# A change to a kernel

A Trainium2 kernel in raw Bass. Each change is traced through the code before it is run; then its result is given, and at the end why.

## The inputs

From the reference program:

~~~python
D_MODEL = 1024
BATCH = 1
SEQ = 256
DEPTH = 1
GRID_W = 64
CTX_LEN = 256
D_MIX = D_MODEL
D_FOURIER = D_MIX // 4
FOURIER_GROUPS = 4
D_FG = D_FOURIER // FOURIER_GROUPS
HEAD_DIM = 64
NA_HEADS = (D_MIX // 2) // HEAD_DIM
D_NA = NA_HEADS * HEAD_DIM
D_CONV = D_MIX - D_FOURIER - D_NA
CONV_WIDTH = 3
D_IN_PROJ = D_FOURIER + 3 * D_NA + 3 * D_CONV
NA_KH = 8
NA_KW = 16
NA_QB = 16
NA_KB = 32
N_GROUPS = 4
EXPERTS_PER_GROUP = 8
N_EXPERTS = N_GROUPS * EXPERTS_PER_GROUP
TOP_K = 2
D_EXPERT = 512
EPS = 1e-6
NEG_INF = -1e30
DEPTH_2 = 4
N_HEADS = D_MODEL // HEAD_DIM
SWA_KV_HEADS = max(1, N_HEADS // 8)
N_MIXERS = 3
SB_BLOCK = 128
MOBA_BLOCK = 256
MOBA_TOPK = 3
MOBA_QCHUNK = 16
SWA_WINDOW = 128
ROPE_THETA = 10000.0
D_FF = -(-8 * D_MODEL // (3 * 256)) * 256
_drawn_inputs = setup_inputs
def setup_inputs(seed=0):
    out = dict(first_inputs(seed))
    for name, value in second_inputs(seed + 1).items():
        if name != "x":
            out[name + "_2"] = value
    return out
def setup_inputs(seed=0):
    import zlib
    import numpy as np
    out = dict(_drawn_inputs(seed))
    spreads = {}
    factors = {'norm2': 2.68,
     'rpb': 8.0,
     'b_rg': 8.0,
     'b_re': 5.396,
     'norm_gain_2': 4.065,
     'moba_qk_gain_2': 8.0,
     'swa_qk_gain_2': 8.0,
     'swa_sinks_2': 200.0}
    for name, (base, spread) in spreads.items():
        noise = np.random.default_rng([zlib.crc32(name.encode()), seed]).standard_normal(out[name].shape)
        drawn = base * np.exp(spread * noise) if base else spread * noise
        out[name] = __import__('jax').numpy.asarray(drawn.astype(out[name].dtype))
    for name, factor in factors.items():
        out[name] = (out[name] * factor).astype(out[name].dtype)
    return out
~~~

## The kernel

This version passes the check below. Parts that the changes do not touch are left out, as marked.

~~~python
from contextlib import ExitStack
import numpy as np
import concourse.bass as bass
from concourse import mybir
F32 = mybir.dt.float32
F32R = mybir.dt.float32r
ALU = mybir.AluOpType
ACT = mybir.ActivationFunctionType
AX = mybir.AxisListType
P = 128
D = 1024
KT = D // P
T = 256
# ... lines 14 to 27 left out
FT = DFF // P
GU = FT // 2
MODS = 6 * KT
RING = 3
SLOT = 4096
# ... lines 33 to 57 left out
PHASES = (
    [("ada_head", N_HEAD - 1, SLOT), ("mix", 2, SLOT), ("na", 3 * NA_PAIRS, SLOT), ("out_0", 2, SLOT), ("moe", 3 * E // 2, SLOT)]
    + [ph for i in range(LAYERS) for ph in
       (*((("kv", 1, 3 * KT * P), ("qs", 2, SLOT)) if KINDS[i] == "swa" else ((f"v_{i}", 2, SLOT), (f"qk_{i}", PAIRS // 2, SLOT))),
        (f"out_{i + 1}", 2, SLOT), (f"gu_{i}", GU, SLOT), (f"down_{i}", KT, FT * P))]
)
FIRST = {}
_at = 0
for _name, _n, _ in PHASES:
    FIRST[_name] = _at
    _at += _n
def build(nc, ins, out):
    layers = range(LAYERS)
    ctx = ExitStack()
    with ctx:
        offset = {}
        def sb(name, shape):
            offset[name] = -(-nc.sbuf_base // 32) * 32
            return ctx.enter_context(nc.sbuf_tensor(name, shape, F32))
        def as_parts(name, shape):
            return nc.alloc_sbuf_tensor_at(name + "_parts", shape, F32R, offset=offset[name])
        def sem(name):
            return ctx.enter_context(nc.semaphore(name))
# ... lines 81 to 86 left out
        xsq = sb("xsq", [P, KT, T])
        xn = sb("xn", [P, KT, T])
        hT = sb("hT", [P, KT, T])
        rinv = sb("rinv", [P, T])
        mixT = sb("mixT", [P, KT, T])
        work = sb("work", [P, 3, 4 * 2 * T])
        gact = [sb(f"gact{s}", [P, 2, T]) for s in range(RING)]
# ... lines 94 to 113 left out
        bank = [ctx.enter_context(nc.psum_tensor(f"bank{i}", [P, 512], F32)) for i in range(8)]
# ... lines 115 to 136 left out
        def split_views(ring, xsq, xn, hT, mixT, work, qk, qn, qr, vv):
            v = {"xsq": xsq, "hT": hT}
            v["whi"] = [(xn if f < 2 else mixT)[:, 4 * (f % 2):4 * (f % 2) + 4, :].rearrange("p a (b n) -> p (a b) n", n=P) for f in range(4)]
            v["whd"] = [b[:, 0:P * (hi - lo)] for b, lo, hi in zip(
                (flat(mixT)[:, 0:4 * T], flat(mixT)[:, 4 * T:], flat(vv), flat(work)[:, FT * T:]), parts, parts[1:])]
            v["hid_hi"] = [b[:, :].rearrange("p (t n) -> p t n", t=2) for b in (qk, qn, qr)] + [
                b[:, 2 * c:2 * c + 2, :] for b in (xn, hT) for c in range(4)]
            v["hid"] = flat(work)[:, 0:FT * T].rearrange("p (f t) -> p f t", f=FT)
            v["w_gu"] = lambda n, f: ring[n % RING][:, :].rearrange("p (k n) -> p k n", k=KT)[:, :, f * P:(f + 1) * P]
            v["w_piece"] = lambda n, f: ring[n % RING][:, f * KT * P:(f + 1) * KT * P]
            v["w_down"] = lambda n, f: ring[n % RING][:, parts[f] * P:parts[f + 1] * P]
            return v
        full = split_views(ring, xsq, xn, hT, mixT, work, qk, qn, qr, vv)
        part = split_views([as_parts(f"ring{s}", [P, SLOT]) for s in range(RING)],
# ... lines 151 to 156 stand in the diff
                    nc.alloc_sbuf_tensor_at("w_out_hi1", [P, KT, P], F32R, offset=offset["gact0"])]
        w_out_hi = [t[:, :, :] for t in w_out_hi] + part["whi"][0:2]
        piece_hi = [w_out_hi[1], w_out_hi[0], nc.alloc_sbuf_tensor_at("piece_hi2", [P, KT, P], F32R, offset=offset["qn"])[:, :, :]]
        piece_hi = [b.rearrange("p k n -> p (k n)") for b in piece_hi]
        vv_all = flat(xn).rearrange("p (t d) -> p t d", t=TT)
        htok = flat(xn).rearrange("p (t d) -> p t d", t=TT)
        pos = logit[:, :, 0:E]
        xg = flat(xsq)[:, 0:KT * PACK * CAP].rearrange("p (k n) -> p k n", k=KT)
        pick = flat(mixT)[:, 0:TT * PACK * CAP].rearrange("p (t n) -> p t n", t=TT)
        spread = flat(mixT)[:, T:2 * T].rearrange("p (t n) -> p t n", t=TT)
# ... lines 167 to 177 left out
        landed = [sem(f"landed{s}") for s in range(RING)]
        used = [sem(f"used{s}") for s in range(RING)]
        loaded, const_loaded, rest_loaded, ctx_loaded, x_loaded, bias_loaded, side_loaded, head_loaded, head_used = (
            sem(n) for n in ("loaded", "const_loaded", "rest_loaded", "ctx_loaded", "x_loaded", "bias_loaded", "side_loaded", "head_loaded", "head_used"))
        sq_added = sem("sq_added")
        ms_ready, ms_two = (sem(n) for n in ("ms_ready", "ms_two"))
        side_landed = [sem(f"side_landed{c}") for c in range(3)]
        spare_landed, spare_used, comb_made = sem("spare_landed"), sem("spare_used"), sem("comb_made")
        ada_landed = [sem(f"ada_landed{s}") for s in range(3)]
        ada_used, ada_taken, mods_taken = sem("ada_used"), sem("ada_taken"), sem("mods_taken")
        halves_landed, halves_sum = sem("halves_landed"), sem("halves_sum")
        rows_ready, ada_cols, ada_sum = sem("rows_ready"), sem("ada_cols"), sem("ada_sum")
        silu_done, mods_step, mods_ready = (sem(n) for n in ("silu_done", "mods_step", "mods_ready"))
        sq_ready, ssq_done, ln_ms, rinv_ready, xn_ready, h_ready = (
            sem(n) for n in ("sq_ready", "ssq_done", "ln_ms", "rinv_ready", "xn_ready", "h_ready"))
        y_done, x_done = sem("y_done"), sem("x_done")
        pool_made = sem("pool_made")
        mix_proj, mix_dve, dft_pe, dft_act = (sem(n) for n in ("mix_proj", "mix_dve", "dft_pe", "dft_act"))
        na = {n: sem("na_" + n) for n in (
            "qk_proj", "qk_ready", "v_ready", "scores", "s_ready", "mx", "m_ready", "e_ready", "rs", "p_ready",
            "t_done", "pt_act", "pt_dve", "o_done", "o_ready", "ada_row", "ada_done", "ada_ready")}
        sk = {n: sem("sb_" + n) for n in (
            "qk_proj", "qk_ready", "v_ready", "scores", "zm_ready", "abs", "exp", "ln", "sp_ready", "suffix",
            "w_ready", "a_ready", "o_done", "o_ready")}
        sf = {n: sem("sf_" + n) for n in (
            "qk_proj", "squared", "ssum", "ln", "rinv", "qn_ready", "rope", "rot", "qr_ready", "v_ready", "scores",
            "s_ready", "mx", "m_ready", "sink_in", "e_ready", "rs", "p_ready", "t_done", "pt_act", "pt_dve",
            "o_done", "o_ready")}
        sw = {n: sem("sw_" + n) for n in ("k_proj", "squared", "sin_ready", "k_ready")}
        route_done, route_act, route_step, hot_ready, top_ready, sel_ready, ranked, win_ready = (
            sem(n) for n in ("route_done", "route_act", "route_step", "hot_ready", "top_ready", "sel_ready", "ranked", "win_ready"))
        tok_turned, tok_act, y_sum = (sem(n) for n in ("tok_turned", "tok_act", "y_sum"))
        comb_turned, comb_ready, comb_sel, comb_bc, moe_gu, moe_silu, moe_mul, moe_hid = (
            sem(n) for n in ("comb_turned", "comb_ready", "comb_sel", "comb_bc", "moe_gu", "moe_silu", "moe_mul", "moe_hid"))
        picked, gathered, x_packed, spread_ready, spread_turned, spread_taken, e_silu, e_hidden, e_turned, e_taken, y_taken, y_spread = (
            sem(n) for n in ("picked", "gathered", "x_packed", "spread_ready", "spread_turned", "spread_taken", "e_silu", "e_hidden",
                             "e_turned", "e_taken", "y_taken", "y_spread"))
# ... lines 215 to 221 stand in the diff
            return ring[n % RING]
        def split_count(i, step, down=False):
            return (GU + KT) * i + (GU if down else 0) + step
        def wait_chunk(eng, n, r=0):
            eng.wait_ge(landed[n % RING], 16 * (n // RING + 1) + 16 * r)
        def wait_used(eng, n, r=0):
            eng.wait_ge(used[n % RING], n // RING + 1 + r)
        def steps(eng, lo, hi, body):
            rounds = (hi - lo) // RING
            if rounds >= 2:
# ... lines 232 to 240 left out
        def moe_branches(eng, expert, packed, before=None, last=None, rest=None):
# ... lines 242 to 257 left out
        def wait_expert(eng, c, h, p):
            if h:
                eng.wait_ge(ada_used, SIDE + c + 1 + 3 * p)
            else:
                wait_used(eng, FIRST["moe"] + c, p)
# ... lines 263 to 267 left out
        k_raw = gact[1][:, :, :].rearrange("p a n -> p (a n)")
        kr = gact[0]
# ... lines 270 to 274 left out
        four_heads = (qk[:, :], gact[2][:, :, :].rearrange("p a n -> p (a n)"))
# ... lines 276 to 285 left out
        def group_of(i, part):
            return (0, 0, 1, 3)[part] if i == 0 else 4 * i + part
# ... lines 288 to 321 left out
        def piece_chunk(layer, p):
            return FIRST[f"v_{layer}"] + p // 4 if p < V_PIECES else FIRST[f"qk_{layer}"] + (p - V_PIECES) // 4
# ... lines 324 to 332 left out
        def _(sp):
# ... lines 334 to 340 left out
            for name, count, width in PHASES:
                n0 = FIRST[name]
                def load(step, r):
                    if n0 + step >= RING:
                        wait_used(sp, n0 + step - RING, r)
                    sp.dma_start(slot(n0 + step)[:, 0:width], ins[name][step + RING * r]).then_inc(landed[(n0 + step) % RING], 16)
                if name == "ada_head":
                    for step in range(count):
                        load(step, 0)
                        for dst, src, landed_in in between[step]:
                            sp.dma_start(dst, src).then_inc(landed_in, 16)
# ... lines 352 to 365 left out
                if name == "mix":
                    for dst, src, landed_in in behind:
                        sp.dma_start(dst, src).then_inc(landed_in, 16)
# ... lines 369 to 372 left out
        def _(pool):
            pool.wait_ge(bias_loaded, 16)
            pool.wait_ge(rest_loaded, 16)
            for c in range(TT * NA_HEADS):
                m = nc.gpsimd.tensor_tensor(b16[:, c, :], b16[:, c, :], cst("mask_na"), ALU.add)
# ... lines 378 to 385 left out
            wait_used(pool, FIRST["out_0"] - RING)
# ... lines 387 to 409 left out
        def _(pe):
            mm = nc.tensor.matmul
            def norm(e):
                b = norm_bank(e)
                for k in range(KT):
                    pe.wait_ge(sq_ready, tiles_before(e) + k + 1)
                    m = mm(b[:, 0:T], cst("ones"), xsq[:, k, :], start=k == 0, stop=k == KT - 1)
                m.then_inc(ssq_done, 1)
            def norm_of_sums(e):
                b = norm_bank(e)
                pe.wait_ge(sq_added, (KT - 2) * (e - 4))
                mm(b[:, 0:T], cst("ones"), xsq[:, 0, :], start=True, stop=False)
                pe.wait_ge(sq_ready, tiles_before(e) + KT)
                mm(b[:, 0:T], cst("ones"), xsq[:, KT - 1, :], start=False, stop=True).then_inc(ssq_done, 1)
            def norm_twice():
                pe.wait_ge(pool_made, 2)
                for k in range(KT):
                    pe.wait_ge(sq_ready, KT * 3 + k + 1)
                    a = mm(bank[3][:, 0:T], cst("ones"), xsq[:, k, :], start=k == 0, stop=k == KT - 1)
                    b = mm(bank[2][:, 0:T], norm_sq[:, k, :], xsq[:, k, :], start=k == 0, stop=k == KT - 1)
                a.then_inc(ssq_done, 1)
                b.then_inc(ssq_done, 1)
            def project(dst, w, lo, h, ready=None):
                for k in range(KT):
                    if ready is not None:
                        pe.wait_ge(h_ready, ready + k + 1)
                    m = mm(dst, w[:, k, lo:lo + P], h[:, k, :], start=k == 0, stop=k == KT - 1)
                return m
            def rows(dst, w, lo, n, h, t0=0, t1=TT, ready=None):
                for t in range(t0, t1):
                    for k in range(KT):
                        if ready is not None and t == t0:
                            pe.wait_ge(h_ready, ready + k + 1)
                        m = mm(dst[:, t, :], h[:, k, t * P:(t + 1) * P], w[:, k, lo:lo + n], start=k == 0, stop=k == KT - 1)
                return m
            def split_product(dst, w, x, start, stop, shared=False):
# ... lines 446 to 451 stand in the diff
                g = group_of(i, 3)
                for c in range(2):
                    n = FIRST[f"out_{i + 1}"] + c
                    for f in range(4):
                        if (c, f) == (1, 0):
                            pe.wait_ge(ada_taken, g + 1)
                        pe.wait_ge(attn_lo, out_splits(i) + 4 * c + f + 1)
                        for k in range(KT):
                            if (c, f, k) == (0, 0, KT - 1):
                                if last_output:
                                    last_output()
                                pe.wait_ge(o_low, PAIRS * (i + 1))
                            m = split_product(bank[(4 + 4 * c + f) % 8][:, 0:T], (w_out_hi[f][:, k, :], part["w_gu"](n, f)[:, k, :]),
# ... lines 465 to 468 left out
            def mix_out(d, k0, k1):
                n = FIRST["out_0"] + d // 4
# ... lines 471 to 487 left out
            def four_tiles(dst, c, w):
                for k in range(4):
                    for q in range(4):
                        kk = 4 * (q // 2) + k
                        m = mm(dst[32 * q:32 * q + 32, :], c[:, kk, :], w[:, kk, q % 2 * T:(q % 2 + 1) * T], start=k == 0, stop=k == 3)
                return m
            def ada(n, dst, r=0):
                wait_chunk(pe, n, r)
                four_tiles(dst, c_wide, chunk3(n, 512)).then_inc(used[n % RING], 1)
            def ada_columns(dst, row, c):
                out4 = dst.rearrange("p (h f c) -> p f h c", h=2, f=2)
# ... lines 499 to 501 left out
            def sum_rows(m, dst):
                pe.wait_ge(ada_sum, sums_before(m) + KT)
                for q in range(4):
                    r = mm(dst[32 * q:32 * q + 32, :], cst("ones", 0, 32), ada_buffer(m)[:, q * T:(q + 1) * T], start=True, stop=True)
# ... lines 506 to 527 left out
            n = FIRST["mix"]
            wait_chunk(pe, n)
            rows(bank[0][:, :].rearrange("p (t n) -> p t n", t=TT), chunk3(n, 512), 0, T, hT, ready=0).then_inc(mix_proj, 1)
            project(bank[1][:, 0:T], chunk3(n, 512), 256, hT)
            project(bank[1][:, T:2 * T], chunk3(n, 512), 384, hT).then_inc(used[n % RING], 1)
# ... lines 533 to 537 left out
            project(bank[2][:, 0:T], chunk3(n, 512), 0, hT)
            project(bank[2][:, T:2 * T], chunk3(n, 512), 128, hT).then_inc(mix_proj, 1)
            pe.wait_ge(rinv_ready, 2)
            project(bank[3][:, 0:T], chunk3(n, 512), 256, hT)
            project(bank[3][:, T:2 * T], chunk3(n, 512), 384, hT).then_inc(used[n % RING], 1)
# ... lines 543 to 563 left out
            n0 = FIRST["na"]
            def na_pair(j, first, last):
                s = slot(n0)
                r = j
                if not last:
                    wait_chunk(pe, n0, r)
# ... lines 570 to 579 left out
                    rows(v4[:, 2:4, :], w, 2 * P, P, hcT).then_inc(used[n0 % RING], 1)
# ... lines 581 to 620 left out
            for d in range(6):
                m = mix_out(d, KT - 1, KT)
                if d % 2:
                    m.then_inc(used[FIRST["out_0"] % RING] if d == 3 else y_done, 1)
            for d in range(6, KT):
                mix_out(d, 0, KT).then_inc(used[(FIRST["out_0"] + 1) % RING] if d == 7 else y_done, 1)
# ... lines 627 to 648 left out
            n0 = FIRST["moe"]
            def expert_chunk(c, h, p):
# ... lines 651 to 653 left out
                wait_chunk(pe, n0 + c, p)
# ... lines 655 to 712 left out
            def expert(e, h, p):
                pe.wait_ge(comb_sel, e + 1)
                mm(bank[3][:, 0:T], cst("ones")[0:E, :], comb_e[:, 0:T], start=True, stop=True).then_inc(comb_bc, 1)
                w_gu = [expert_chunk(c, h, p).rearrange("p (k n) -> p k n", k=4) for c in range(2)]
# ... lines 717 to 744 left out
            def rest():
                norm_twice()
                for i in layers:
# ... lines 748 to 910 left out
                    def swa_keys():
                        n = FIRST["kv"]
                        wait_chunk(pe, n)
                        w = chunk3(n, 3 * P)
                        project(bank[0][:, 0:T], w, 0, hT, x0)
                        project(bank[0][:, T:2 * T], w, P, hT).then_inc(sw["k_proj"], 1)
                        rows(bank[1][:, 0:T].rearrange("p (t n) -> p t n", t=TT), w, 2 * P, P, hT).then_inc(used[n % RING], 1)
                        pe.wait_ge(sw["squared"], 1)
                        mm(bank[2][:, :], cst("headones"), xsq[:, 0:2, :], start=True, stop=True).then_inc(sf["ssum"], 1)
                    def swa_query(j, k0, k1):
                        n = FIRST["qs"] + j // 4
# ... lines 922 to 924 left out
                        for k in range(k0, k1):
                            m = mm(bank[j % 2][:, 0:T], w[:, k, j % 4 * P:(j % 4 + 1) * P], hT[:, k, :], start=k == 0, stop=k == KT - 1)
                        if k1 == KT:
                            m.then_inc(used[n % RING] if j % 4 == 3 else sf["qk_proj"], 1)
                    def swa_square_sum(j):
                        pe.wait_ge(sw["squared"], j + 2)
                        mm(bank[2][:, 0:T], cst("headones"), xsq[:, 0, :], start=True, stop=True).then_inc(sf["ssum"], 1)
# ... lines 932 to 991 left out
                    else:
                        moba()
                    pe.wait_ge(o_low, PAIRS * (i + 1) - 1)
                    out_proj(i, {"sb": lambda: sb_output(PAIRS - 1), "swa": lambda: swa_values(PAIRS - 1), "moba": lambda: moba_output(PAIRS - 1)}[KINDS[i]])
                    if i + 1 in layers:
                        pe.wait_ge(x_done, KT * (2 + 2 * i) + 4)
                        group_rows(group_of(i + 1, 0), "ffn", 0, 1)
                    norm_of_sums(5 + 2 * i)
                    if i + 1 in layers:
                        group_rows(group_of(i + 1, 0), "ffn", 1)
# ... lines 1002 to 1016 stand in the diff
                            pe.wait_ge(w_lo, 4 * split_count(i, 0) + f + 1)
# ... lines 1018 to 1025 stand in the diff
                    for step in range(RING):
# ... lines 1027 to 1033 stand in the diff
                    def down(step, r):
                        n = n1 + step
                        if step >= RING - 1:
                            pe.wait_ge(x_done, KT * (3 + 2 * i) + step - (RING - 1) + RING * r)
                        b = bank[5 + step % RING]
                        for f in range(4):
                            pe.wait_ge(w_lo, 4 * split_count(i, step, True) + f + 1 + 4 * RING * r)
                            for k in range(parts[f], parts[f + 1]):
                                if step == 0:
                                    pe.wait_ge(f_lo, GU * i + k // 2 + 1)
                                at = (k - parts[f]) * P
                                m = split_product(b[:, 0:T], (part["whd"][f][:, at:at + P], part["w_down"](n, f)[:, at:at + P]),
                                                  (part["hid_hi"][k // 2][:, k % 2, :], part["hid"][:, k, :]), k == 0, k == FT - 1)
                            m.then_inc(tile_done if f < 3 else used[n % RING], 1)
# ... lines 1048 to 1052 left out
        def _(act):
            A = nc.scalar.activation
# ... lines 1055 to 1058 left out
            def silu_tables():
                nc.scalar.preload_act_table(ACT.Silu)
            def norm(e, src, ready, out_t, g, shift, between=None, high=None, early=None, middle=None, mods=2):
                for k in range(KT):
# ... lines 1063 to 1066 left out
                    A(xsq[:, k, :], src[:, k, :], ACT.Square).then_inc(sq_ready, 1)
# ... lines 1068 to 1070 left out
                A(lnms, norm_bank(e)[:, 0:T], ACT.Ln, scale=1.0 / D, bias=cst("eps")).then_inc(ln_ms, 1)
                act.wait_ge(ln_ms, e + 1)
                A(rinv[:, :], lnms, ACT.Exp, scale=-0.5).then_inc(rinv_ready, 1)
                act.wait_ge(mods_ready, mods)
                for k in range(KT):
# ... lines 1076 to 1078 left out
                    if high is not None:
                        A(part["xsq"][:, k, :], xn[:, k, :], ACT.Identity, bias=shift(k)).then_inc(h_hi, 1)
                    else:
                        A(out_t[:, k, :], xn[:, k, :], ACT.Identity, scale=g(k), bias=shift(k)).then_inc(h_ready, 1)
            act.wait_ge(loaded, 16)
            A(c_wide[:, :, :].rearrange("p k (r c) -> p k r c", c=2),
              vc("c").rearrange("p (k c) -> p k c", c=2).unsqueeze(2).broadcast_to([P, KT, 16, 2]), ACT.Silu).then_inc(silu_done, 1)
            A(c2_wide[:, :, :], vc("c2").unsqueeze(2).broadcast_to([P, KT, 32]), ACT.Silu)
# ... lines 1087 to 1097 left out
            def squares(src):
                for k in range(KT):
                    A(xsq[:, k, :], src[:, k, :], ACT.Square).then_inc(sq_ready, 1)
            def inverse(e):
                act.wait_ge(ssq_done, e + 1)
                A(qn[:, T:2 * T], bank[3][:, 0:T], ACT.Ln, scale=1.0 / D, bias=cst("eps")).then_inc(ln_ms, 1)
                act.wait_ge(ln_ms, e + 1)
                A(rinv2[e], qn[:, T:2 * T], ACT.Exp, scale=-0.5).then_inc(rinv_ready, 1)
            def modulated(e, dst, g, shift):
                for k in range(KT):
                    act.wait_ge(xn_ready, KT * e + k + 1)
                    A(dst[:, k, :], xn[:, k, :], ACT.Identity, scale=g(k), bias=shift(k)).then_inc(h_ready, 1)
# ... lines 1110 to 1114 left out
            modulated(0, hT, gcol(0), scol(mod, 0))
# ... lines 1116 to 1122 left out
            copy(gact[0][:, :, :], bank[2][:, :].rearrange("p (t n) -> p t n", t=2)).then_inc(dft_act, 1)
# ... lines 1124 to 1132 left out
            def na_pair(j, first, last):
                if not first:
                    act.wait_ge(na["m_ready"], j)
                    for c in range(4):
                        m = A(prob[:, c, :], soft[:, c, :], ACT.Exp, bias=stat[:, 1, c:c + 1], accum_out=stat[:, 2, c:c + 1])
# ... lines 1138 to 1166 left out
            A(rt[:, 4, :, 0:G], rt[:, 0, :, 0:G], ACT.Exp).then_inc(route_act, 1)
            act.wait_ge(top_ready, 1)
            A(small[:, 8, :], small[:, 7, :], ACT.Exp).then_inc(route_act, 1)
            act.wait_ge(ada_used, 3)
            copy(row_out(2), four_of(group_bank("norm2", 2))).then_inc(rows_ready, 1)
            n0 = FIRST["moe"]
            def pack(p, first=False, last=False):
                for h in range(PACK):
                    e = PACK * p + h
                    wait_expert(act, 1, h, p)
                    A(ge, bank[0][:, 0:P], ACT.Silu).then_inc(e_silu, 1)
# ... lines 1178 to 1183 left out
            def expert(e, h, p):
                for f in range(FT_E):
# ... lines 1186 to 1189 left out
                    A(gact[f % 3][:, 0, :], bank[f % 3][:, 0:T], ACT.Silu).then_inc(moe_silu, 1)
# ... lines 1191 to 1202 left out
            for k in range(KT):
# ... lines 1204 to 1206 left out
                A(xsq[:, k, :], xT[:, k, :], ACT.Square).then_inc(sq_ready, 1)
            act.wait_ge(ssq_done, 5)
            A(ln_two, bank[3][:, 0:T], ACT.Ln, scale=1.0 / D, bias=cst("eps")).then_inc(ln_ms, 1)
            act.wait_ge(ln_ms, 4)
            A(ms_inv, ln_two, ACT.Exp, scale=-1.0).then_inc(ms_ready, 1)
            A(rinv[:, :], ln_two, ACT.Exp, scale=-0.5).then_inc(rinv_ready, 1)
            act.wait_ge(ms_two, 1)
            A(u_two, u_two, ACT.Ln, scale=1.0 / D, bias=cst("eps")).then_inc(ln_ms, 1)
            act.wait_ge(ln_ms, 5)
            A(r_two, u_two, ACT.Exp, scale=-0.5).then_inc(rinv_ready, 1)
            for k in range(KT):
                act.wait_ge(xn_ready, KT * 3 + k + 1)
                A(part["xsq"][:, k, :], xn[:, k, :], ACT.Identity, bias=mod[:, k:k + 1]).then_inc(h_hi, 1)
            for i in layers:
# ... lines 1221 to 1230 left out
                def cast_out(c, f):
# ... lines 1232 to 1234 left out
                    copy(w_out_hi[f], full["w_gu"](n, f)).then_inc(attn_hi, 1)
                def sb():
# ... lines 1237 to 1241 left out
                    for j in range(PAIRS + 1):
                        if j >= 1:
                            act.wait_ge(sk["zm_ready"], base + j)
                            A(lne, soft_l[:, 0:2, 0:TRI], ACT.Abs).then_inc(sk["abs"], 1)
                            act.wait_ge(sk["abs"], base + j)
                            A(lne, lne, ACT.Exp, scale=-1.0).then_inc(sk["exp"], 1)
                            act.wait_ge(sk["exp"], base + j)
                            A(lne, lne, ACT.Ln, bias=1.0).then_inc(sk["ln"], 1)
# ... lines 1250 to 1265 left out
                        if j >= 1:
                            act.wait_ge(sk["w_ready"], base + j)
                            A(probT_l[:, :, 0:TRI], prob_l[:, 2:4, 0:TRI], ACT.Exp).then_inc(sk["a_ready"], 1)
# ... lines 1269 to 1272 left out
                def moba_square(g, x):
                    wait_piece_used(act, i, V_PIECES + 4 * g + 2 * x + 1)
                    A(four_sq, bank[x][:, :], ACT.Square).then_inc(sf["squared"], 1)
                def moba_inverse(g, x):
                    act.wait_ge(sf["ssum"], 2 * g + x + 1)
                    A(four_rinv[x], bank[2][:, x * T:(x + 1) * T], ACT.Ln, scale=1.0 / HD, bias=cst("eps")).then_inc(sf["ln"], 1)
                    act.wait_ge(sf["ln"], 2 * g + x + 1)
                    A(four_rinv[x], four_rinv[x], ACT.Exp, scale=-0.5).then_inc(sf["rinv"], 1)
# ... lines 1281 to 1338 left out
                def swa_inverse(n, cols, dst_ln, dst):
                    act.wait_ge(sf["ssum"], base + n)
                    A(dst_ln, cols, ACT.Ln, scale=1.0 / HD, bias=cst("eps")).then_inc(sf["ln"], 1)
                    act.wait_ge(sf["ln"], base + n)
                    A(dst, dst_ln, ACT.Exp, scale=-0.5).then_inc(sf["rinv"], 1)
                def swa_raw(j):
                    if j % 4 == 3:
                        wait_used(act, FIRST["qs"] + j // 4)
# ... lines 1347 to 1349 left out
                    A(xsq[:, 0, :], bank[j % 2][:, 0:T], ACT.Square).then_inc(sw["squared"], 1)
                def swa_exp(j):
                    act.wait_ge(sf["m_ready"], base + j + 1)
                    for h in range(2):
                        for q, cols in enumerate((slice(0, P), slice(P, TRI))):
                            c = 2 * h + q
                            A(prob_l[:, h, cols], soft_l[:, h, cols], ACT.Exp, bias=stat[:, 1, c:c + 1], accum_out=stat[:, 2, c:c + 1])
                    act.wait_ge(sf["sink_in"], j + 1)
                    A(stat[:, 5, :], stat[:, 4, :], ACT.Exp).then_inc(sf["e_ready"], 1)
                def swa():
                    act.wait_ge(sw["k_proj"], 1)
                    copy(k_raw, bank[0][:, :])
                    A(xsq[:, 0:2, :], pair_of(bank[0]), ACT.Square).then_inc(sw["squared"], 1)
# ... lines 1363 to 1391 left out
                for f in range(4):
                    if f < 3:
                        act.wait_ge(y_done, 3 + 6 * i + f + 1)
                    else:
                        wait_used(act, FIRST[f"out_{i + 1}"])
                    cast_out(1, f)
                n0 = FIRST[f"gu_{i}"]
                n1 = FIRST[f"down_{i}"]
                def split(step, r, f, down=False):
                    n = (n1 if down else n0) + step
                    if down and step == 0 and f < 2:
                        if f == 0:
                            act.wait_ge(tile_done, 3 * split_count(i, GU))
                        else:
                            wait_used(act, n - 1)
                    elif (down or step) and f < 3:
                        act.wait_ge(tile_done, 3 * split_count(i, step - 1, down) + f + 1 + 3 * RING * r)
                    elif down or step:
                        wait_used(act, n - 1, r)
                    elif f < 2:
                        act.wait_ge(y_done, 3 + 6 * i + 3 + f + 1)
                    else:
                        wait_used(act, n0 - 1)
                    if not down and step == 1 and f < 2:
                        act.wait_ge(h_lo, split_norms(i, True) + KT)
# ... lines 1417 to 1424 stand in the diff
                        if f == 2:
                            silu(step - 1, r)
                        split(step, r, f)
                wait_chunk(act, n0)
                split(0, 0, 0)
                norm(5 + 2 * i, xT, (x_done, KT * (2 + 2 * i), 1), hT, gcol(2), scol(mod, 3 * KT), lambda: split(0, 0, 2), early=lambda: split(0, 0, 1), high=True, mods=4 + 2 * i)
                split(0, 0, 3)
                if i + 1 in layers:
                    group_out(group_of(i + 1, 0), "ffn")
                silu_tables()
                for step in range(1, RING):
                    gate_up(step, 0)
                steps(act, RING, GU, gate_up)
                def hidden(p):
                    act.wait_ge(ffn_hid, GU * i + p + 1)
                    copy(part["hid_hi"][p], hid[:, 2 * p:2 * p + 2, :]).then_inc(f_hi, 1)
                for p in range(3):
                    hidden(p)
                wait_chunk(act, n1)
                split(0, 0, 0, True)
                silu(GU - 1, 0)
                if i + 1 in layers:
                    log_exp_tables()
                for p in range(3, GU):
                    hidden(p)
                    if p == 4:
                        split(0, 0, 1, True)
                    if p == 6:
                        for f in range(2, 4):
                            split(0, 0, f, True)
                def down(step, r):
                    wait_chunk(act, n1 + step, r)
                    for f in range(4):
                        split(step, r, f, True)
# ... lines 1459 to 1464 left out
        def _(dve):
# ... lines 1466 to 1481 left out
            def split_tiles(before, shift, scaled, middle=None):
                for k in range(3):
                    scaled(k).then_inc(xn_ready, 1)
                for k in range(KT):
                    dve.wait_ge(h_hi, before + k + 1)
                    V.scalar_tensor_tensor(part["hT"][:, k, :], xn[:, k, :], mod[:, shift + k:shift + k + 1], part["xsq"][:, k, :].bitcast(F32),
                                           ALU.add, ALU.subtract).then_inc(h_lo, 1)
# ... lines 1489 to 1493 left out
            def update(c, f, n, a, g):
# ... lines 1495 to 1499 left out
                V.scalar_tensor_tensor(xT[:, d, :], bank[(4 + d) % 8][:, 0:T], mod[:, g * KT + d:g * KT + d + 1], xT[:, d, :],
                                       ALU.mult, ALU.add).then_inc(x_done, 1)
            def add_squares(e, k0, k1):
                for k in range(k0, k1):
# ... lines 1504 to 1506 left out
                    V.tensor_tensor(xsq[:, 0, :], xsq[:, 0, :], xsq[:, k, :], ALU.add).then_inc(sq_added, 1)
# ... lines 1508 to 1523 left out
            then(V.tensor_tensor(mod[:, 0:2 * KT], m2[:, :, 0], vc("b_ada", 0, 2 * KT), ALU.add), "mods")
            then(V.tensor_tensor(modc[:, :], m2[:, :, 1], vc("b_ada", 0, 2 * KT), ALU.add), "mods")
            V.scalar_tensor_tensor(gain[:, 0, :], mod[:, KT:2 * KT], 1.0, vc("norm1"), ALU.add, ALU.mult)
            V.scalar_tensor_tensor(gain[:, 1, :], modc[:, KT:2 * KT], 1.0, vc("norm1"), ALU.add, ALU.mult).then_inc(mods_ready, 1)
            normalise_in(1, ctxT)
            n = FIRST["mix"] + 1
            wait_used(dve, n)
            dve.wait_ge(dft_act, 2)
            ch, cv = gact[1], gact[2]
            then(V.tensor_tensor(ch[:, :, :], gact[0][:, :, :], bank[3][:, :].rearrange("p (t n) -> p t n", t=2), ALU.mult), "mods")
            for f in range(2):
                tap = [vc("w_conv", 3 * f + t, 1) for t in range(3)]
                then(V.tensor_scalar(cv[:, f, :], ch[:, f, :], tap[1], None, ALU.mult), "mods")
                then(V.scalar_tensor_tensor(cv[:, f, 1:T], ch[:, f, 0:T - 1], tap[0], cv[:, f, 1:T], ALU.mult, ALU.add), "mods")
# ... lines 1538 to 1542 left out
            def na_pair(j, first, last):
                if not first:
# ... lines 1545 to 1551 left out
                    V.tensor_reduce(stat[:, 0, :], soft[:, :, :], AX.X, ALU.max).then_inc(na["mx"], 1)
# ... lines 1553 to 1564 left out
                if not last:
                    wait_used(dve, FIRST["na"] + 1, j)
                    V.tensor_copy(ada_rows[:, 0, :], bank[2][:, 0:T])
                    wait_used(dve, FIRST["na"] + 2, j)
# ... lines 1569 to 1571 left out
                    wait_used(dve, FIRST["na"], j)
                    V.tensor_copy(vv[:, :, :], bank[1][:, :].rearrange("p (t n) -> p t n", t=4)).then_inc(na["v_ready"], 1)
                    dve.wait_ge(na["ada_done"], j + 1)
                    V.tensor_tensor(mod[:, bass.ds(2 * KT + 8 * j, 8)], bank[2][:, 0:8],
                                    vec[:, bass.ds(VEC["b_ada"][0] + 2 * KT + 8 * j, 8)], ALU.add).then_inc(na["ada_ready"], 1)
# ... lines 1577 to 1582 left out
            V.scalar_tensor_tensor(gain[:, 2, :], mod[:, 4 * KT:5 * KT], 1.0, vc("norm2"), ALU.add, ALU.mult).then_inc(mods_ready, 1)
            for d, (b, at) in enumerate(((0, 0), (0, T), (2, 0), (2, T), (1, 0), (1, T), (6, 0), (7, 0))):
                if d == 2 or d == 7:
                    wait_used(dve, FIRST["out_0"] + d // 4)
                elif d in (0, 4, 6):
                    dve.wait_ge(y_done, d // 2 if d else 1)
                V.scalar_tensor_tensor(xT[:, d, :], bank[b][:, at:at + T], mod[:, 2 * KT + d:2 * KT + d + 1], xT[:, d, :],
                                       ALU.mult, ALU.add).then_inc(x_done, 1)
            def take_mods(g):
# ... lines 1592 to 1594 left out
                V.tensor_tensor(mod[:, lo:lo + n], halves[:, 0, 0:n], halves[:, 1, 0:n], ALU.add).then_inc(halves_sum, 1)
                dve.wait_ge(halves_sum, g + 1)
                V.tensor_tensor(mod[:, lo:lo + n], mod[:, lo:lo + n], vc("b_ada2", MODS * i + lo, n), ALU.add).then_inc(mods_taken, 1)
                dve.wait_ge(mods_taken, g + 1)
                if g == 0 or chunks[0] % 6 == 3:
                    half = (chunks[-1] - 3) // 6 % 2
                    at = 3 * KT * half + KT
                    V.scalar_tensor_tensor(gain[:, 2 * half, :], mod[:, at:at + KT], 1.0, vc("gains2", (2 * i + half) * KT, KT),
                                           ALU.add, ALU.mult).then_inc(mods_ready, 1)
# ... lines 1604 to 1642 left out
            V.tensor_tensor(R(2), R(7), R(9), ALU.add).then_inc(sel_ready, 1)
# ... lines 1644 to 1666 left out
            V.tensor_tensor(comb[:, :, :], R(10), R(11), ALU.add).then_inc(comb_made, 1)
            dve.wait_ge(comb_made, 1)
            n0 = FIRST["moe"]
# ... lines 1670 to 1693 left out
            def expert(e, h, p):
                V.tensor_scalar(comb_e[:, :], combT[:, :], const[0:E, bass.ds(CONST["ident"][0] + e, 1)], None,
                                ALU.mult).then_inc(comb_sel, 1)
                for f in range(FT_E):
                    dve.wait_ge(moe_silu, 4 * e + f + 1)
                    V.tensor_tensor(gact[f % 3][:, 1, :], gact[f % 3][:, 0, :], bank[f % 3][:, T:2 * T], ALU.mult).then_inc(moe_mul, 1)
# ... lines 1700 to 1706 left out
                    V.tensor_tensor(hid[:, f, :], gact[f % 3][:, 1, :], bank[3][:, 0:T], ALU.mult).then_inc(moe_hid, 1)
            moe_branches(dve, expert, packed, take_comb)
            dve.wait_ge(ada_used, LATE)
            for d in range(KT):
                V.scalar_tensor_tensor(xT[:, d, :], bank[4 + d // 2][:, (d % 2) * T:(d % 2 + 1) * T],
                                       mod[:, 5 * KT + d:5 * KT + d + 1], xT[:, d, :], ALU.mult, ALU.add).then_inc(x_done, 1)
# ... lines 1713 to 1715 left out
            def low_piece(i, p):
                dve.wait_ge(attn_hi, piece_splits(i) + p + 1)
                n = piece_chunk(i, p)
                V.tensor_tensor(part["w_piece"](n, p % 4), full["w_piece"](n, p % 4), piece_hi[p % 3].bitcast(F32), ALU.subtract).then_inc(attn_lo, 1)
# ... lines 1720 to 1729 left out
            for i in layers:
# ... lines 1731 to 1738 left out
                    V.tensor_tensor(part["w_gu"](n, f), full["w_gu"](n, f), w_out_hi[f][:, :, :].bitcast(F32),
                                    ALU.subtract).then_inc(attn_lo, 1)
# ... lines 1741 to 1747 left out
                def sb():
# ... lines 1749 to 1754 left out
                    for j in range(PAIRS + 1):
                        if j >= 1:
# ... lines 1757 to 1767 left out
                            V.scalar_tensor_tensor(soft_l[:, 2:4, 0:TRI], soft_l[:, 0:2, 0:TRI], 0.0, prob_l[:, 0:2, 0:TRI],
                                                   ALU.max, ALU.add).then_inc(sk["sp_ready"], 1)
# ... lines 1770 to 1791 left out
                def moba_rope(g, x):
# ... lines 1793 to 1805 left out
                    V.tensor_tensor(four_heads[x][:, T:2 * T], four_norm[:, T:2 * T], four_sin[:, 0:T], ALU.add).then_inc(sf["qr_ready"], 1)
                def moba_maxima(j):
# ... lines 1808 to 1814 left out
                    V.tensor_reduce(stat[:, 4 * r, 1:4:2], soft_l[:, 2 * r:2 * r + 2, P:TRI], AX.X, ALU.max).then_inc(sf["mx"], 1)
# ... lines 1816 to 1873 left out
                def swa_turned(j):
# ... lines 1875 to 1878 left out
                    V.tensor_tensor(qr[:, 0:T], xn[:, 4, :], xn[:, 6, :], ALU.add).then_inc(sf["qr_ready"], 1)
                def swa_maxima(j):
                    dve.wait_ge(sf["scores"], base + j + 1)
                    for h in range(2):
                        m = V.scalar_tensor_tensor(soft_l[:, h, 0:TRI], bank[4 + h][:, 0:TRI], SCALE, cst("mask_swa"), ALU.mult, ALU.add)
                    m.then_inc(sf["s_ready"], 1)
                    dve.wait_ge(sf["s_ready"], base + j + 1)
                    V.tensor_reduce(stat[:, 6, 0:4:2], soft_l[:, 0:2, 0:P], AX.X, ALU.max)
                    V.tensor_reduce(stat[:, 6, 1:4:2], soft_l[:, 0:2, P:TRI], AX.X, ALU.max).then_inc(sf["mx"], 1)
# ... lines 1888 to 1892 left out
                def swa_scale(j):
                    dve.wait_ge(sf["e_ready"], base + j + 1)
                    V.tensor_tensor(stat[:, 7, :], stat[:, 2, :], stat[:, 5, :], ALU.add).then_inc(sf["rs"], 1)
# ... lines 1896 to 1902 left out
                def swa():
# ... lines 1904 to 1911 left out
                    wait_used(dve, FIRST["kv"])
# ... lines 1913 to 1918 left out
                    V.tensor_tensor(kr[:, :, :], xn[:, 4:6, :], xn[:, 6:8, :], ALU.add).then_inc(sw["k_ready"], 1)
# ... lines 1920 to 1949 left out
                def first_low(f):
                    dve.wait_ge(w_hi, 4 * split_count(i, 0) + f + 1)
                    n = FIRST[f"gu_{i}"]
                    V.tensor_tensor(part["w_gu"](n, f), full["w_gu"](n, f), w_out_hi[f].bitcast(F32), ALU.subtract).then_inc(w_lo, 1)
                for c in range(2):
                    for f in range(4):
                        if (c, f) == (1, 3):
                            take_mods(group_of(i, 3))
                        update(c, f, FIRST[f"out_{i + 1}"] + c, 1 + i, 2)
# ... lines 1959 to 1961 left out
                            first_low(0)
                            add_squares(5 + 2 * i, 1, 4)
                        if (c, f) == (1, 2):
                            first_low(1)
                            add_squares(5 + 2 * i, 4, KT - 1)
                def split(step, r, f, down=False):
                    dve.wait_ge(w_hi, 4 * split_count(i, step, down) + f + 1 + 4 * RING * r)
                    n = FIRST[f"down_{i}" if down else f"gu_{i}"] + step
                    if down:
                        m = V.tensor_tensor(part["w_down"](n, f), full["w_down"](n, f), part["whd"][f].bitcast(F32), ALU.subtract)
# ... lines 1972 to 1987 stand in the diff
                if i + 1 not in layers:
# ... lines 1989 to 1999 stand in the diff
                def hidden(p):
# ... lines 2001 to 2010 stand in the diff
                        split(0, 0, 1, True)
                    if p == 6:
                        for f in range(2, 4):
                            split(0, 0, f, True)
                def gated(step, r):
                    wait_used(dve, FIRST[f"down_{i}"] + step, r)
                    d = step + RING * r
                    x = xT[:, bass.ds(d, 1), :]
                    V.scalar_tensor_tensor(x, bank[5 + step % RING][:, 0:T].unsqueeze(1), mod[:, bass.ds(5 * KT + d, 1)], x,
                                           ALU.mult, ALU.add).then_inc(x_done, 1)
                def down(step, r):
                    for f in range(4):
                        if f == 2:
                            gated(step - 1, r)
                        split(step, r, f, True)
# ... lines 2026 to 2159 left out
~~~

## The check

Each version is built for the chip and then run in the instruction-level simulator with its race detector on. The run must end, and the outputs must be finite and agree with the reference within bounds. A version can fail by a data race, a semaphore race, a deadlock, NaN or inf, wrong values, a read of memory that it has not written, or a refusal by the build. The simulator fills memory that was never written with NaN and refuses most reads of bytes that still belong to an earlier tile. The race detector takes semaphore waits and drains, with what follows from them, as order. Queue order serves between TensorE's matmuls and transposes, except in the row-tile case below; on another engine it does not order a compute instruction's write after an earlier compute instruction's read, whatever the distance. It also counts as data races, when nothing orders them, two engines on one PSUM bank and 32-partition quadrant, reads included; two matmuls from different row tiles of one tiling mode into one bank and quadrant; and two Pool instructions in which different Q7 cores both read or both write the same 16 partitions, the cores being counted from each operand's start partition. A wait on an engine's compute instruction covers its earlier compute instructions. Most reads of SBUF or PSUM bytes last written under another tensor's name are refused, padding included.

## Change 1, to the kernel above

~~~diff
--- before.py
+++ after.py
@@ -151,6 +151,8 @@
                            *(as_parts(n, [P, KT, T]) for n in ("xsq", "xn", "hT", "mixT")), as_parts("work", [P, 3, 4 * 2 * T]),
                            *(as_parts(n, [P, 2 * T]) for n in ("qk", "qn", "qr")), as_parts("vv", [P, 4, P]))
         hid = full["hid"]
+        h_parts = nc.alloc_sbuf_tensor_at("h_parts", [P, 3, KT, T], F32R, offset=offset["xsq"])
+        part["xsq"], part["hT"] = h_parts[:, 0, :, :], h_parts[:, 2, :, :]
         mix_hi = nc.alloc_sbuf_tensor_at("mix_hi", [P, KT, T], F32R, offset=offset["work"] + 4 * 4096)
         mix_lo = nc.alloc_sbuf_tensor_at("mix_lo", [P, KT, T], F32R, offset=offset["mixT"])
         w_out_hi = [nc.alloc_sbuf_tensor_at("w_out_hi0", [P, KT, P], F32R, offset=offset["const_sb"] + 4 * CONST["dft"][0]),
@@ -215,7 +217,7 @@
         attn_hi, attn_lo, o_low, piece_used = (sem(n) for n in ("attn_hi", "attn_lo", "o_low", "piece_used"))
         w_hi, w_lo, h_hi, h_lo, f_hi, f_lo, tile_done = (
             sem(n) for n in ("w_hi", "w_lo", "h_hi", "h_lo", "f_hi", "f_lo", "tile_done"))
-        ffn_silu, ffn_hid = sem("ffn_silu"), sem("ffn_hid")
+        ffn_silu, ffn_hid, gu_sum = sem("ffn_silu"), sem("ffn_hid"), sem("gu_sum")
         stored = sem("stored")
         block = ctx.enter_context(nc.Block())
         def slot(n):
@@ -446,6 +448,9 @@
                 for a, b in ((0, 0), (0, 1), (1, 0)):
                     m = mm(dst, w[a], x[b], start=start and (a, b) == (0, 0), stop=stop and a == 1, skip_group_check=shared)
                 return m
+            def wide_product(dst, w, k, start, stop):
+                mm(dst[:, :], w[0], h_parts[:, 0:3:2, k, :], start=start, stop=False)
+                return mm(dst[:, 0:T], w[1], h_parts[:, 0, k, :], start=False, stop=stop)
             def chunk3(n, cols):
                 return slot(n)[:, 0:KT * cols].rearrange("p (k n) -> p k n", k=KT)
             def out_proj(i, last_output=None):
@@ -1002,15 +1007,12 @@
                     n0 = FIRST[f"gu_{i}"]
                     def gate_up(step, r):
                         n = n0 + step
-                        s = step % RING
-                        if step >= RING:
-                            pe.wait_ge(ffn_hid, GU * i + step - (RING - 1) + RING * r)
                         for f in range(2 if step == 0 else 0, 4):
+                            if step > 0:
+                                pe.wait_ge(gu_sum, 4 * (GU * i + step - 1) + f + 1 + 4 * RING * r)
                             pe.wait_ge(w_lo, 4 * split_count(i, step) + f + 1 + 4 * RING * r)
                             for k in range(KT):
-                                dst = bank[2 * s + f // 2][:, f % 2 * T:(f % 2 + 1) * T]
-                                m = split_product(dst, (part["whi"][f][:, k, :], part["w_gu"](n, f)[:, k, :]), (part["xsq"][:, k, :], part["hT"][:, k, :]),
-                                                  k == 0, k == KT - 1)
+                                m = wide_product(bank[f], (part["whi"][f][:, k, :], part["w_gu"](n, f)[:, k, :]), k, k == 0, k == KT - 1)
                             m.then_inc(tile_done if f < 3 else used[n % RING], 1)
                     def first_gate_up():
                         for f in range(2):
@@ -1018,8 +1020,7 @@
                         for k in range(KT):
                             pe.wait_ge(h_lo, split_norms(i, True) + k + 1)
                             for f in range(2):
-                                m = split_product(bank[0][:, f * T:(f + 1) * T], (w_out_hi[f][:, k, :], part["w_gu"](n0, f)[:, k, :]),
-                                                  (part["xsq"][:, k, :], part["hT"][:, k, :]), (k, f) == (0, 0), k == KT - 1, True)
+                                m = wide_product(bank[f], (w_out_hi[f][:, k, :], part["w_gu"](n0, f)[:, k, :]), k, k == 0, k == KT - 1)
                                 if k == KT - 1:
                                     m.then_inc(tile_done, 1)
                     first_gate_up()
@@ -1027,7 +1028,7 @@
                         gate_up(step, 0)
                     steps(pe, RING, GU, gate_up)
                     if i + 1 in layers:
-                        pe.wait_ge(ffn_hid, GU * i + GU - 1)
+                        pe.wait_ge(gu_sum, 4 * (GU * i + GU - 1) + 1)
                         pe.wait_ge(ada_taken, group_of(i + 1, 1))
                         group_rows(group_of(i + 1, 1), "down")
                     n1 = FIRST[f"down_{i}"]
@@ -1417,8 +1418,8 @@
                     copy(w_out_hi[f] if not down and step == 0 and f < 2 else (part["whd"] if down else part["whi"])[f], (full["w_down"] if down else full["w_gu"])(n, f)).then_inc(w_hi, 1)
                 def silu(step, r):
                     s = step % RING
-                    wait_used(act, n0 + step, r)
-                    A(gact[s][:, :, :], bank[2 * s][:, :].rearrange("p (t n) -> p t n", t=2), ACT.Silu).then_inc(ffn_silu, 1)
+                    act.wait_ge(gu_sum, 4 * (GU * i + step) + 2 + 4 * RING * r)
+                    A(gact[s][:, :, :], gact[s][:, :, :], ACT.Silu).then_inc(ffn_silu, 1)
                 def gate_up(step, r):
                     wait_chunk(act, n0 + step, r)
                     for f in range(4):
@@ -1972,16 +1973,23 @@
                     else:
                         m = V.tensor_tensor(part["w_gu"](n, f), full["w_gu"](n, f), part["whi"][f].bitcast(F32), ALU.subtract)
                     m.then_inc(w_lo, 1)
-                def product(step, r):
-                    s = step % RING
-                    dve.wait_ge(ffn_silu, GU * i + step + 1 + RING * r)
-                    V.tensor_tensor(hid[:, bass.ds(2 * step + 2 * RING * r, 2), :], gact[s][:, :, :],
-                                    bank[2 * s + 1][:, :].rearrange("p (t n) -> p t n", t=2), ALU.mult).then_inc(ffn_hid, 1)
-                def gate_up(step, r):
+                def gather_halves(step, f):
+                    if f < 3:
+                        dve.wait_ge(tile_done, 3 * split_count(i, step) + (2 if step == 0 and f == 0 else f + 1))
+                    else:
+                        wait_used(dve, FIRST[f"gu_{i}"] + step)
+                    V.tensor_reduce(gact[step % RING][:, f, :] if f < 2 else hid[:, 2 * step + f - 2, :],
+                                    bank[f][:, :].rearrange("p (n t) -> p t n", n=2), AX.X, ALU.add).then_inc(gu_sum, 1)
+                def product(step):
+                    dve.wait_ge(ffn_silu, GU * i + step + 1)
+                    dve.wait_ge(gu_sum, 4 * (GU * i + step + 1))
+                    two = hid[:, 2 * step:2 * step + 2, :]
+                    V.tensor_tensor(two, gact[step % RING][:, :, :], two, ALU.mult).then_inc(ffn_hid, 1)
+                def gate_up(step):
                     for f in range(4):
-                        if f == 2:
-                            product(step - 1, r)
-                        split(step, r, f)
+                        gather_halves(step - 1, f)
+                        split(step, 0, f)
+                    product(step - 1)
                 if i + 1 in layers:
                     split(0, 0, 2)
                 normalise_split(5 + 2 * i, split_norms(i, True), 2, 3 * KT)
@@ -1989,11 +1997,11 @@
                     split(0, 0, 2)
                 split(0, 0, 3)
                 for step in range(1, RING):
-                    gate_up(step, 0)
+                    gate_up(step)
                     if step == 2 and i + 1 in layers:
                         take_mods(group_of(i + 1, 0))
                 for step in range(RING, GU):
-                    gate_up(step, 0)
+                    gate_up(step)
                     if i + 1 in layers and step < RING + 6:
                         half = (step - RING) % 2
                         sum_chunk(12 * (i + 1) + 3 + (step - RING) // 2, 4 * half, 4 * half + 4)
@@ -2001,10 +2009,12 @@
                     dve.wait_ge(f_hi, GU * i + p + 1)
                     two = slice(2 * p, 2 * p + 2)
                     V.tensor_tensor(part["hid"][:, two, :], hid[:, two, :], part["hid_hi"][p].bitcast(F32), ALU.subtract).then_inc(f_lo, 1)
-                for p in range(3):
-                    hidden(p)
+                for f in range(3):
+                    gather_halves(GU - 1, f)
+                    hidden(f)
+                gather_halves(GU - 1, 3)
                 split(0, 0, 0, True)
-                product(GU - 1, 0)
+                product(GU - 1)
                 for p in range(3, GU):
                     hidden(p)
                     if p == 4:
~~~

### Trace

**Step 1. The hunks.**
1. `h_parts`, [P, 3, KT, T] F32R at `offset["xsq"]`. `part["xsq"]` and `part["hT"]` become its planes 0 and 2.
2. New semaphore `gu_sum`.
3. `wide_product`: one matmul over 512 columns of a bank, one over columns 0:T.
4. PE `gate_up`: the banks become `bank[f]`, and the `ffn_hid` wait becomes a `gu_sum` wait.
5. `first_gate_up` uses banks 0 and 1.
6. The wait before the "down" group moves to `gu_sum`.
7. ACT `silu` waits `gu_sum` and runs in place on `gact[s]`.
8. DVE gains `gather_halves`. `product` is in SBUF, and `gate_up` is reordered.
9. The calls of `gate_up` lose `r`.
10. The tail interleaves gathers 0..2 of step GU-1 with `hidden(0..2)`.

**Step 2. Does `h_parts` cover the right bytes?** `sb("xsq")`, `sb("xn")` and `sb("hT")` follow each other, each 8·256·4 = 8192 bytes and a multiple of 32. Plane 1 is therefore xn and plane 2 is hT. ACT writes plane 0 through `part["xsq"]` and DVE writes plane 2 through `part["hT"]`, both looked up when the code runs, so both carry the new name. The slice `0:3:2` picks planes 0 and 2 and skips xn, where `whi[0:2]` is written as `xn_parts`. `hid_hi` and `whi` captured their own views, and their writers and readers share those. The names agree.

**Step 3. Arithmetic and legality of `wide_product`.** The old terms were w0·x0, w0·x1 and w1·x0. Now columns 0:T hold w0·hi + w1·hi, and T:2T hold w0·lo. Their sum is the same value. The output is 512 fp32, one bank. A 2-D bank destination with a [P, 2, T] moving operand already stands in `mm(bank[2][:, :], cst("headones"), xsq[:, 0:2, :]...)`. At k = 0 the wide matmul clears the bank's bits and sets all 512 columns, and the narrow one then adds to 0:T. At k = 1..7 everything adds.

Columns T:2T never get `stop=True`. The Trainium skill's PSUM page says that `last_mm` has no observable effect and that a synchronised read in mid-group is allowed. Whether any group bookkeeping objects is not printed. The last matmul into each bank does carry stop. This stays a residual risk.

**Step 4. Bank reuse inside the gate loop.** PE at step s, tile f waits `4 * (GU * i + step - 1) + f + 1`. With GU = 11, i = 0, step 1, f = 0 it waits for 1, which is gather(0,0). For step 4 in the rolled loop (r = 0), f = 2, it waits for 15, which is gather(3,2), since gathers of step 3 give 13..16. For step 10, reached as an unrolled tail, f = 3 waits for 40, gather(9,3). Each bank is read before it is cleared again. The gathers are the only incrementers of `gu_sum` and sit on one engine, so each value has one meaning.

**Step 5. Step 0 enters banks 0..3 earlier. Who still reads them?** `out_proj` with c = 1 uses (8 + f) % 8 = 0..3, read by `update`. `first_gate_up` waits `h_lo`, which follows the norm over all eight updated tiles, so those reads are over. `norm_bank` is read by the Ln ahead of `h_hi`, so it is over too.

The "ffn" group is riskier. ACT reads it in `group_out`, after `split(0, 0, 3)`, while PE may already write banks 2 and 3. `group_bank` is left out. The PE starts that group after only `KT * (2 + 2 * i) + 4`, that is, after the updates of banks 4..7 and before those of 0..3. In a passing kernel the bank of the part started there must lie in 4..7, which the new gate loop never touches, and the rest likely lies there too. That likely closes it.

**Step 6. The "down" group.** The old wait, `ffn_hid` at GU - 1, released step 9's banks 0 and 1. The new value is 4·10 + 1 = 41, gather(10,0), which releases bank 0 only. If the group sits in bank 0, this is exact. If it sat in bank 1, gather(10,1) could race with it. The bank is not printed, so the step rests on a constant that looks matched to bank 0. The down tiles use banks 5..7, which the gate loop no longer uses.

**Step 7. gact and `w_out_hi[1]`.** `w_out_hi1` starts at gact0 and is 4096 bytes, covering gact0 and gact1. PE reads it for tile 1 of step 0. Gather(0,0) writes gact[0], so it must wait for tile 1, and `2 if step == 0 and f == 0` does so. DVE's own read in `first_low(1)` went through `w_lo` to PE and back through `tile_done`.

On reuse, gather(3,0) writes gact[0] after product(0) read it on the same queue. Queue order does not serve there. Product(2), just ahead, waits `gu_sum` 12. That is gather(2,3), issued after product(1), so product(0) is covered. The later trips repeat this distance.

Silu(s) waits 4s + 2, the gathers of both gate halves. Product waits `ffn_silu` for silu and 4(s+1) for its own up halves in `hid`. Same-engine reads after writes are guarded.

**Step 8. `hid` is written earlier.** Gather(0,2) writes `hid[:, 0, :]` after `split(1,0)` waited for ACT's step 1 copy, which ACT issues after `group_out`. A buffer that ACT still used there is ordered. PE's reads of `mix_hi` in work precede tile 2 on the PE queue, and `tile_done` covers them. The `tensor_reduce` view is [P, T, 2] over X with a [P, T] result, fp32, PSUM to SBUF, which is legal on VectorE.

**Step 9. The wait that `silu` lost.** Silu(10) used to wait for the whole of step 10. Now 42 covers tiles 0 and 1 only. What does ACT write next? `hidden(3)` and `hidden(4)` write xn[0:4], which is `whi[0]`, read by tile 0 and done. `hidden(5)` onward comes after `split(0, 0, 1, True)`, whose `wait_used(act, n - 1)` covers step 10 entirely, so hT chunks 7..10 and `whi[1]` are safe. `split(0, 0, 0, True)` writes mixT's first half, `whi[2]`, after tile_done 3·11, tile 2 of step 10. No loss there.

**Step 10. Deadlock.** In a middle step ACT does splits 0 and 1, then silu(s-1), which needs gather(s-1,1). DVE reaches that gather after split(s,0), which needs only ACT split 0. Gather(s-1,3) needs PE tile 3 of s-1, whose `w_lo` and `gu_sum` were both given in the previous round. Product(s-1) needs silu(s-1), issued before ACT's split 2.

In the tail, `hidden(0..2)` on DVE needs ACT's `hidden(0..2)`, which need only products 0..2. ACT's `split(0,0,0,True)` needs PE tile 2 of step 10, which needs gather(9,2), already done. Silu(10) needs gather(10,1), which precedes DVE's wait on that split. PE's wait for 41 is met by gather(10,0), which needs nothing later. There is no cycle.

**Step 11. Weighing.** Nothing printed fails. The riskiest new access is gather(0,0) into gact[0] over `w_out_hi[1]`, closed by the special `tile_done` count of 2. The residual doubts are the unseen "down" bank (a race if it is bank 1) and the view taken of columns T:2T without a stop. The forecast is that the version passes.

Verdict before the run: it passes the check (chance of passing: 80 in 100).

### Result

The version passed the check. It also gave the right result on a Trainium2 chip.

## Why change 1 passed

A near version failed with a data race:

~~~text
RaceCondition: Single-core race (core 0)
READ(work) without proper synchronization with prior op WRITE(work) which is DVE instruction #533, but this READ is only synchronized with DVE instructions through #531.
Prior Instruction I-21278 : DVE TensorReduce wait:S[tile_done]>=3 out=[dt.float32@work_set:[[6144, 128], [1, 256]]] in=[dt.float32@bank2_set:[[512, 128], [1, 256], [256, 2]]] op=AluOpType.add axis=AxisListType.X  update:S[gu_sum]++1
Current Instruction I-21286 : DVE TensorTensor wait:S[ffn_silu]>=1 out=[dt.float32@work_set:[[6144, 128], [1, 512]]] in=[dt.float32@gact0_set:[[512, 128], [1, 512]], dt.float32@work_set:[[6144, 128], [1, 512]]] op=AluOpType.mult  update:S[ffn_hid]++1
~~~

From that version to this one:

~~~diff
--- before.py
+++ after.py
@@ -1983,4 +1983,5 @@
                 def product(step):
                     dve.wait_ge(ffn_silu, GU * i + step + 1)
+                    dve.wait_ge(gu_sum, 4 * (GU * i + step + 1))
                     two = hid[:, 2 * step:2 * step + 2, :]
                     V.tensor_tensor(two, gact[step % RING][:, :, :], two, ALU.mult).then_inc(ffn_hid, 1)
~~~

The weakest place is the new `product`. The up halves used to be read from PSUM. Now `gather_halves(step, 2)` and `(step, 3)` write them to `hid` on DVE, and `product` reads them there on the same engine.

`ffn_silu` does not order that pair. `silu` waits only for `gu_sum` at `4 * (GU * i + step) + 2`, so it carries back the gathers of f = 0 and 1. At step 0, i = 0 that is 2. The kept line, `dve.wait_ge(gu_sum, 4 * (GU * i + step + 1))`, asks for 4, and only DVE gathers increment `gu_sum`, in issue order, so all four are complete.

The near version lacks that line. Its message names TensorReduce I-21278 from `bank2` (f = 2), waiting `tile_done` >= 3 and writing `work`, against TensorTensor I-21286, waiting `ffn_silu` >= 1. That read was ordered only through DVE #531, and the write is #533.

The message supplies the deciding rule. The VectorE page agrees that a same-engine read after write needs a semaphore. It also says that one intervening DVE op removed the stale read it measured, and here `split` stands between the last gather and `product`. Whether the near version harms a chip was not run.

The trace in hindsight. The forecast was right. Step 7 decided it: silu waits for 4s + 2, product for 4(s+1), "for its own up halves in `hid`", which is exactly the wait whose removal raced. Recounted, the values hold: 1, 15 and 40 in step 4, 41 in step 6, 42 and 3·11 in step 9. 

Step 5 rested on the unprinted `group_bank`, inferred from the passing kernel. Step 6 left the "down" bank open. Step 3 left open columns T:2T without a stop. The pass shows that builder and checker accept all three, and the separate chip run gave the right result.

To carry over. When an operand moves from PSUM to an SBUF buffer that the same VectorE queue fills, check that the consumer's wait covers the last of those writes. To carry over as well: of VectorE's own writes, a wait on another engine's result covers only what that engine had waited for, with what follows from those waits.
